# A change to a kernel

A Trainium2 kernel in Tile. Each change is traced through the code before it is run; then its result is given, and at the end why.

## The inputs

From the reference program:

~~~python
D_MODEL = 1024
BATCH = 1
SEQ = 512
DEPTH = 2
HEAD_DIM = 64
BLOCK = 128
A_HEADS = 8
A_KV = 2
WINDOW = 128
B_HEADS = 8
B_KV = 2
GRID_W = 64
C_WIDTH = 512
C_GROUPS = 4
C_GROUP_DIM = C_WIDTH // C_GROUPS
CHUNK = 128
N_BRANCH = 3
BRANCH_WIDTH = 512
ROPE_THETA = 10000.0
MEM_LEN = 256
X_HEADS = 4
X_HEAD_DIM = 128
X_WIDTH = X_HEADS * X_HEAD_DIM
D_FF = 2816
CONV_W = 3
ALPHA = (2 * DEPTH) ** 0.25
BETA = (8 * DEPTH) ** -0.25
LN_EPS = 1e-5
RMS_EPS = 1e-6
A_Q_W = A_HEADS * HEAD_DIM
A_KV_W = A_KV * HEAD_DIM
B_Q_W = B_HEADS * HEAD_DIM
B_KV_W = B_KV * HEAD_DIM
IN_SIZES = (A_Q_W, A_KV_W, A_KV_W, B_Q_W, B_KV_W, B_KV_W, 2 * C_WIDTH, N_BRANCH * D_MODEL)
D_IN = sum(IN_SIZES)
kernel_name = "hybrid_gated_window_axial_gmlp_encoder"
_drawn_inputs = setup_inputs
def setup_inputs(seed: int = 0) -> dict:
    key = jax.random.key(seed)
    ks = jax.random.split(key, 26)
    def nrm(k, shape, scale):
        return jax.random.normal(k, shape, dtype=jnp.float32) * scale
    L = DEPTH
    return {
        "x": nrm(ks[0], (BATCH, SEQ, D_MODEL), 1.0),
        "mem": nrm(ks[1], (BATCH, MEM_LEN, D_MODEL), 1.0),
        "w_in": nrm(ks[2], (L, D_MODEL, D_IN), D_MODEL ** -0.5),
        "b_gate": nrm(ks[3], (L, N_BRANCH * D_MODEL), 0.1),
        "a_sink": nrm(ks[4], (L, A_HEADS), 1.0),
        "b_q_gain": 1.0 + nrm(ks[5], (L, HEAD_DIM), 0.02),
        "b_k_gain": 1.0 + nrm(ks[6], (L, HEAD_DIM), 0.02),
        "c_ln_g": 1.0 + nrm(ks[7], (L, C_WIDTH), 0.02),
        "c_ln_b": nrm(ks[8], (L, C_WIDTH), 0.02),
        "c_ws": nrm(ks[9], (L, C_GROUPS, CHUNK, CHUNK), CHUNK ** -0.5),
        "c_bs": 1.0 + nrm(ks[10], (L, C_GROUPS, CHUNK), 0.02),
        "w_branch": nrm(ks[11], (L, N_BRANCH, BRANCH_WIDTH, D_MODEL), BRANCH_WIDTH ** -0.5),
        "w_mix_out": nrm(ks[12], (L, D_MODEL, D_MODEL), BETA * D_MODEL ** -0.5),
        "ln1_g": 1.0 + nrm(ks[13], (L, D_MODEL), 0.02),
        "ln1_b": nrm(ks[14], (L, D_MODEL), 0.02),
        "x_wq": nrm(ks[15], (L, D_MODEL, X_WIDTH), D_MODEL ** -0.5),
        "x_wkv": nrm(ks[16], (L, D_MODEL, 2 * X_WIDTH), D_MODEL ** -0.5),
        "x_wo": nrm(ks[17], (L, X_WIDTH, D_MODEL), BETA * X_WIDTH ** -0.5),
        "ln2_g": 1.0 + nrm(ks[18], (L, D_MODEL), 0.02),
        "ln2_b": nrm(ks[19], (L, D_MODEL), 0.02),
        "f_w_up": nrm(ks[20], (L, D_MODEL, 2 * D_FF), D_MODEL ** -0.5),
        "f_conv_k": nrm(ks[21], (L, CONV_W, 2 * D_FF), CONV_W ** -0.5),
        "f_conv_b": nrm(ks[22], (L, 2 * D_FF), 0.02),
        "f_w_down": nrm(ks[23], (L, D_FF, D_MODEL), BETA * D_FF ** -0.5),
        "ln3_g": 1.0 + nrm(ks[24], (L, D_MODEL), 0.02),
        "ln3_b": nrm(ks[25], (L, D_MODEL), 0.02),
    }
def setup_inputs(seed=0):
    import zlib
    import numpy as np
    out = dict(_drawn_inputs(seed))
    spreads = {}
    factors = {'b_gate': 5.629,
     'a_sink': 32.198,
     'b_q_gain': 8.0,
     'b_k_gain': 8.0,
     'c_ln_g': 8.0,
     'c_ln_b': 21.757,
     'c_bs': 8.0,
     'f_conv_b': 6.126}
    for name, (base, spread) in spreads.items():
        noise = np.random.default_rng([zlib.crc32(name.encode()), seed]).standard_normal(out[name].shape)
        drawn = base * np.exp(spread * noise) if base else spread * noise
        out[name] = __import__('jax').numpy.asarray(drawn.astype(out[name].dtype))
    for name, factor in factors.items():
        out[name] = (out[name] * factor).astype(out[name].dtype)
    return out
~~~

## The kernel

This version passes the check below. Parts that the changes do not touch are left out, as marked.

~~~python
import math
from contextlib import ExitStack
import numpy as np
import concourse.bass as bass
import concourse.tile as tile
from concourse import mybir
from concourse._compat import with_exitstack
F32 = mybir.dt.float32
F32R = mybir.dt.float32r
AF = mybir.ActivationFunctionType
ALU = mybir.AluOpType
AX = mybir.AxisListType
P = 128
S = 512
NT = S // P
DM = 1024
KD = DM // P
NLAYER = 2
# ... lines 19 to 33 left out
def layer_chunks():
# ... lines 35 to 49 left out
    keys += [("down", c) for c in range(2 * NPAIR // 2)]
# ... lines 51 to 58 left out
class Step:
    def __init__(self, fn, chunks=(), urgent=False):
        self.fn = fn
        self.chunks = list(chunks)
        self.urgent = urgent
@with_exitstack
def encoder_kernel(ctx: ExitStack, tc: tile.TileContext, x_in, xt_in, mem_in, w_in, pp_in, ln_in, cln_in, ws_in, co_in, out):
# ... lines 66 to 68 left out
    wpool = ctx.enter_context(tc.tile_pool(name="wpool", bufs=N_WSLOT))
# ... lines 70 to 76 left out
    ps_t = ctx.enter_context(tc.tile_pool(name="ps_t", bufs=2, space=PSUM))
    X = {}
    xT = cpool.tile([P, NT, 2, KD, P], F32R, name="xT")
    dram = ctx.enter_context(tc.tile_pool(name="dram", bufs=1, space=bass.MemoryType.DRAM))
    x_keep = dram.tile([S, DM], F32, name="x_keep")
    rope = cpool.tile([P, 2, NT, 64], F32, name="rope")
    btab = cpool.tile([P, 4, NT, 64], F32, name="btab")
# ... lines 84 to 89 left out
    def acc_tile(n=512):
        return ps_acc.tile([P, 512], F32, tag="acc", name="acc")
    def pv_tile():
        return ps_pv.tile([P, 512], F32, tag="pv", name="pv")
    def s_tile():
        return ps_s.tile([P, 512], F32, tag="s", name="s")
    def t_tile(dt=F32):
        return ps_t.tile([P, 4, P], dt, tag="t", name="t")
    def big_tile(shape, dt, name):
        return big.tile(shape, dt, tag="big", name=name)
# ... lines 100 to 116 left out
        nc.tensor.matmul(ps, lhsT=lh, rhs=rh, start=first, stop=False)
        nc.tensor.matmul(ps, lhsT=lh, rhs=rl, start=False, stop=False)
        nc.tensor.matmul(ps, lhsT=ll, rhs=rh, start=False, stop=last)
# ... lines 120 to 131 left out
    class Weights:
# ... lines 133 to 138 left out
        def plan(self, steps):
            for i, st in enumerate(steps):
                for key in st.chunks:
                    if key not in self.pos:
                        self.pos[key] = len(self.order)
                        self.order.append(key)
                        self.raw_order += raws_of(key)
                        self.last.append(i)
                        self.first.append(i)
                    else:
                        self.last[self.pos[key]] = i
        def load(self):
            key = self.raw_order[self.nl]
            while self.nl >= self.freed + N_RAW:
                self.late.pop(0)()
            r = wpool.tile([P, 1024], F32, tag="raw", name="raw", bufs=N_RAW)
# ... lines 155 to 158 left out
        def split(self):
# ... lines 160 to 172 left out
            def finish():
                for sl, r in lo:
                    split_lo(t[:, 1, sl], r, t[:, 0, sl])
                for k in last_raws(key):
                    del self.raw[k]
                    self.done.add(k)
# ... lines 179 to 181 left out
            self.late.append(finish)
            self.tiles[j] = t
            self.ns += 1
        def finish_lo(self):
            while self.late:
                self.late.pop(0)()
        def split_sums(self, t, l, c):
# ... lines 189 to 194 left out
            elif i == 1:
                u = kv_p.tile([P, 512], F32, tag="k", name="usum")
                v.tensor_tensor(out=u, in0=ra[:, lo], in1=rb[:, lo], op=ALU.add)
                v.tensor_tensor(out=rb[:, lo], in0=rb[:, lo], in1=rb[:, hi], op=ALU.add)
                parts = [(hi, u), (lo, rb[:, lo])]
            elif i == 2:
                self.finish_lo()
                v.tensor_tensor(out=ra[:, lo], in0=ra[:, lo], in1=rb[:, lo], op=ALU.add)
                v.tensor_tensor(out=ra[:, hi], in0=ra[:, hi], in1=ra[:, lo], op=ALU.add)
# ... lines 204 to 216 left out
        def place(self, key):
            ap = self.apart_of(key)
            if ap is None:
                self.slots.append(self.ns)
                return wpool.tile([P, 2, 1024], F32R, tag="w", name="w")
            if ap[0] not in self.apart:
                self.apart[ap[0]] = big_tile([P, 2, 2, 1024], F32R, "wa")
# ... lines 224 to 232 left out
        def pump(self, step):
# ... lines 234 to 237 left out
            while self.late and (len(self.late) > new or self.first[self.nlo] <= step + 1):
                self.late.pop(0)()
# ... lines 240 to 261 left out
    def proj_fm(ps, key, hf=None):
        w = W.get(key, KD, P)
        ts = slice(0, NT) if hf is None else slice(2 * hf, 2 * hf + 2)
# ... lines 265 to 269 left out
    def xT_step(t):
        def fn():
            for i in range(2):
                pt = t_tile()
                for j in range(4):
                    k = 4 * i + j
                    nc.tensor.transpose(pt[:, j, :], X[0][:, t, k * P:(k + 1) * P], ident)
                evac_T(xT[:, t, 0, 4 * i:4 * i + 4, :], xT[:, t, 1, 4 * i:4 * i + 4, :], pt)
            pump()
        return Step(fn)
    ln_stats = {}
    def residual(t, half, ps):
        xs = X[0][:, t, half * 512:(half + 1) * 512]
        nc.vector.scalar_tensor_tensor(out=xs, in0=xs, scalar=ALPHA, in1=ps, op0=ALU.mult, op1=ALU.add)
# ... lines 284 to 286 left out
    def ln_finish(t, g, b):
        st = ln_stats.pop(t)
# ... lines 289 to 296 left out
        for hf in range(2):
            xt = X[0][:, t, hf * 512:hf * 512 + 512]
            nc.vector.scalar_tensor_tensor(out=xt, in0=xt, scalar=rs, in1=b[hf], op0=ALU.mult, op1=ALU.add)
    def bcast_row(dst, src):
        nc.scalar.dma_start(out=dst, in_=src)
    def load_ln(l, i, tiles=None):
# ... lines 303 to 316 left out
            if nb == 1:
                nc.vector.tensor_tensor(out=o4[:, :, 0, s, :], in0=s4[:, :, 0, 1 - s, :],
                                        in1=n4[:, 0, s, :][:, None, :].to_broadcast([P, nh, w]), op=ALU.mult)
            else:
                nc.vector.tensor_tensor(out=o4[:, :, :, s, :], in0=s4[:, :, :, 1 - s, :],
                                        in1=n4[:, :, s, :][:, None, :, :].to_broadcast([P, nh, nb, w]), op=ALU.mult)
# ... lines 323 to 334 stand in the diff
        last_layer = l == NLAYER - 1
        def params():
            dma = nc.sync if l == 0 else nc.scalar
            dma.dma_start(out=pp, in_=pp_in[l])
            act(hbias, pp[:, PP_GATE:PP_GATE + 24], AF.Copy, scale=0.5)
            cl = kv_p.tile([P, 2, 512], F32, tag="k", name="cln")
            dma.dma_start(out=cl[:, 0, :], in_=cln_in[l, 0].partition_broadcast(P))
            dma.dma_start(out=cl[:, 1, :], in_=cln_in[l, 1].partition_broadcast(P))
            R["cln"] = cl
            wr = p_tile(name="wsraw")
            dma.dma_start(out=wr, in_=ws_in[l])
            ws = kv_p.tile([P, 2, 4, P], F32R, tag="v", name="ws", bufs=2)
            wr3 = wr.rearrange("p (g i) -> p g i", g=4)
# ... lines 348 to 356 stand in the diff
            b4 = base.rearrange("p (c t d) -> p c t d", c=2, t=NT)
            for i in range(4):
                g = pp[:, PP_GAIN + i * 64:PP_GAIN + (i + 1) * 64]
                nc.gpsimd.tensor_tensor(out=btab[:, i], in0=b4[:, i % 2],
# ... lines 361 to 366 stand in the diff
                g = p_tile(name="gv")
                act(g, ps, AF.Gelu)
                st, mv = sm(6, "bn6"), sm(2, "mv")
                nc.vector.bn_stats(out=st, in_=g)
                nc.vector.bn_aggr(out=mv, in_=st)
                ve = sm(1, "ve")
# ... lines 373 to 376 left out
                nc.vector.scalar_tensor_tensor(out=g, in0=g, scalar=rs, in1=R["cln"][:, 1, :],
                                               op0=ALU.mult, op1=ALU.add)
                vc = R["vc"]
                split_hi(vc[:, 0, t, :], g)
                split_lo(vc[:, 1, t, :], g, vc[:, 0, t, :])
            return Step(fn, [K("v", c) for c in range(4)])
        def u_step(t):
            def fn():
                ps = acc_tile()
                proj_tm(ps, [K("u", c) for c in range(4)], 2, 512, t)
                pump()
                act(R["u"][:, t, :], ps, AF.Gelu)
            return Step(fn, [K("u", c) for c in range(4)])
        def sg_step(g):
            def fn():
                ps = pv_tile()
                ws, vc, u = R["ws"], R["vc"], R["u"]
                cs = slice(g * P, (g + 1) * P)
                mm3(ps, ws[:, 0, g, :], ws[:, 1, g, :], vc[:, 0, :, cs], vc[:, 1, :, cs], True, True)
                nc.vector.scalar_tensor_tensor(
                    out=u[:, :, cs], in0=ps.rearrange("p (n c) -> p n c", n=NT),
                    scalar=pp[:, PP_BS + g:PP_BS + g + 1], in1=u[:, :, cs], op0=ALU.add, op1=ALU.mult)
            return Step(fn)
        def tc_step(g):
            def fn():
                if g == 0:
                    R["C"] = big_tile([P, 2, 4, 512], F32R, "brC")
                pt = t_tile()
                for n in range(NT):
                    nc.tensor.transpose(pt[:, n, :], R["u"][:, n, g * P:(g + 1) * P], ident)
                p2 = pt.rearrange("p n c -> p (n c)")
                evac_T(R["C"][:, 0, g, :], R["C"][:, 1, g, :], p2)
                pump()
            return Step(fn)
        def q_step(nm, t):
            chunks = [K(nm + "q", c) for c in range(4)]
            def fn():
                if t == 0:
                    R["qs"] = big_tile([P, NT, 8, 128], F32R, "qs")
                ps = acc_tile()
                proj_tm(ps, chunks, 2, 512, t)
# ... lines 418 to 421 left out
                if nm == "a":
                    rope_rot(t1, t2, s3, rope[:, 0, t, :], rope[:, 1, t, :], 8, 32)
                    nc.gpsimd.tensor_tensor(out=t1, in0=t1, in1=t2, op=ALU.add)
                else:
                    rs = rms(s3, p_tile((P, 8, 64), name="rtn"), 8)
                    rope_rot(t1, t2, s3, btab[:, 0, t, :], btab[:, 1, t, :], 8, 16)
                    nc.gpsimd.tensor_tensor(out=t1, in0=t1, in1=t2, op=ALU.add)
# ... lines 429 to 432 left out
            return Step(fn, chunks)
        def rms(src, tmp, nh):
            act(tmp, src, AF.Square)
            ss = sm(nh, "ss%d" % nh)
            nc.vector.tensor_reduce(out=ss, in_=tmp, axis=AX.X, op=ALU.add)
            nc.vector.tensor_scalar(out=ss, in0=ss, scalar1=1.0 / 64, scalar2=RMS_EPS, op0=ALU.mult, op1=ALU.add)
            return rstd_of(ss, nh, "rs%d" % nh)[:, :, None].to_broadcast([P, nh, 64])
        def qT_step(nm, t):
            def fn():
                if t == 0:
                    R["Q"] = big_tile([P, 8, S], F32R, "Q")
                for i in range(2):
                    pt = t_tile(F32R)
                    for j in range(4):
                        nc.tensor.transpose(pt[:, j, :], R["qs"][:, t, 4 * i + j, :], ident_r)
                    dst = R["Q"][:, 4 * i:4 * i + 4, t * P:(t + 1) * P]
                    if i == 0:
                        split_hi(dst, pt.bitcast(F32))
                    else:
                        nc.vector.tensor_copy(dst, pt.bitcast(F32))
                pump()
            return Step(fn)
        def kv_step(nm, t):
            chunks = [K(nm + "kv", c) for c in range(2)]
            def fn():
                if t == 0:
                    R["V"] = kv_p.tile([P, NT, 2, 128], F32R, tag="v", name="V", bufs=2)
                acc = acc_tile()
                ps = acc[:, 0:256]
                proj_tm(ps, chunks, 4, 256, t)
# ... lines 463 to 470 left out
                if nm == "a":
                    rope_rot(t1, t2, s3, rope[:, 0, t, :], rope[:, 1, t, :], 2, 32)
                    nc.vector.tensor_tensor(out=t1, in0=t1, in1=t2, op=ALU.add)
                else:
                    rs = rms(s3, tk[:, 2], 2)
                    rope_rot(t1, t2, s3, btab[:, 2, t, :], btab[:, 3, t, :], 2, 16)
                    nc.vector.tensor_tensor(out=t1, in0=t1, in1=t2, op=ALU.add)
# ... lines 478 to 483 left out
            return Step(fn, chunks)
        def kT_step(t):
            def fn():
                if t == 0:
                    R["Kt"] = kv_p.tile([P, 4, S], F32R, tag="k", name="Kt")
                ks = R.pop(("ks", t))
                pt = t_tile(F32R)
                for i in range(4):
                    nc.tensor.transpose(pt[:, i, :], ks[:, i // 2, i % 2].rearrange("p a d -> p (a d)"), ident_r)
                nc.vector.tensor_copy(R["Kt"][:, :, t * P:(t + 1) * P], pt.bitcast(F32))
                pump()
            return Step(fn)
        def a_keys(q):
            return max(0, q - 1), min(NT - 1, q + 1)
        def aS_step(u):
            def fn():
# ... lines 500 to 503 left out
                for qi in range(2):
# ... lines 505 to 514 left out
                    nc.vector.tensor_tensor_reduce(out=pm, in0=ps, in1=mask[:, m0:m0 + w], op0=ALU.add, op1=ALU.max,
                                                   scale=1.0, scalar=-3e38, accum_out=mx[:, qi:qi + 1])
                    pr_t.append(pm)
                sink = pp[:, PP_SINK + h:PP_SINK + h + 1]
                nm = sm(2, "nm")
                nc.vector.tensor_scalar(out=nm, in0=mx, scalar1=sink, scalar2=-1.0, op0=ALU.max, op1=ALU.mult)
                es, ss = sm(2, "es"), sm(2, "ssum")
                for qi in range(2):
                    act(pr_t[qi], pr_t[qi], AF.Exp, bias=nm[:, qi:qi + 1], accum_out=ss[:, qi:qi + 1])
                act(es, nm, AF.Exp, bias=sink)
                nc.vector.tensor_tensor(out=ss, in0=ss, in1=es, op=ALU.add)
                rs = sm(2, "rsm")
                nc.vector.reciprocal(rs, ss)
                for qi in range(2):
                    nc.gpsimd.tensor_scalar(out=pr_t[qi], in0=pr_t[qi], scalar1=rs[:, qi:qi + 1], scalar2=0.0,
                                            op0=ALU.mult, op1=ALU.add)
                R["P", u] = pr_t
            return Step(fn, urgent=True)
        def aT_step(u):
            def fn():
                if u == 0:
                    R["PT"] = big_tile([P, 2, 10, P], F32R, "PTa")
                PT = R["PT"]
                pr = u % 2
                pr_t = R.pop(("P", u))
                for qi in range(2):
                    q = 2 * pr + qi
                    k0, k1 = a_keys(q)
                    nb = k1 - k0 + 1
                    pt = t_tile()
                    for i in range(nb):
                        nc.tensor.transpose(pt[:, i, :], pr_t[qi][:, i * P:(i + 1) * P], ident)
                    b0 = (0, 1, 4, 7)[q]
                    sl = slice(b0, b0 + 2 * nb - 1, 2)
                    evac_T(PT[:, 0, sl, :], PT[:, 1, sl, :], pt[:, 0:nb, :])
            return Step(fn, urgent=True)
        def evac_pv(nm, h, ps):
            b = 64 * (h % 2)
            if h == 0:
                R[nm] = big_tile([P, 2, 4, 512], F32R, "br" + nm)
# ... lines 555 to 558 left out
            nc.vector.tensor_tensor(out=o[b:b + 64, :], in0=ps[0:64, :], in1=o[b:b + 64, :], op=ALU.add)
            if h % 2 == 1:
                br = R[nm]
                evac_T(br[:, 0, h // 2, :], br[:, 1, h // 2, :], o)
        def aPV_step(h):
            def fn():
                ps = pv_tile()
                PT = R["PT"]
                base = (0, 2, 5, 8)
                n = 0
                for kt in range(NT):
                    q0, q1 = a_keys(kt)
                    nq = q1 - q0 + 1
                    for hl in range(2):
                        nc.tensor.matmul(ps[:, q0 * P:(q1 + 1) * P], lhsT=R["V"][:, kt, h // 4, :],
                                         rhs=PT[:, hl, base[kt]:base[kt] + nq, :],
                                         start=n == 0, stop=n == 7, skip_group_check=True)
                        n += 1
                evac_pv("A", h, ps)
            return Step(fn, urgent=True)
        def bS_step(u):
            def fn():
                h, pr = u // 2, u % 2
                kv = h // 4
                nm, ss = sm(2, "nm"), sm(2, "ssum")
                pr_t = []
                for qi in range(2):
# ... lines 586 to 590 left out
                    nc.vector.tensor_reduce(out=nm[:, qi:qi + 1], in_=ps, axis=AX.X, op=ALU.max, negate=True)
                    pm = pm_slot(2 * u + qi)
                    act(pm, ps, AF.Exp, bias=nm[:, qi:qi + 1], accum_out=ss[:, qi:qi + 1])
                    pr_t.append(pm)
                rs = sm(2, "rsm")
                nc.vector.reciprocal(rs, ss)
                for qi in range(2):
                    nc.gpsimd.tensor_scalar(out=pr_t[qi], in0=pr_t[qi], scalar1=rs[:, qi:qi + 1], scalar2=0.0,
                                            op0=ALU.mult, op1=ALU.add)
                R["P", u] = pr_t
            return Step(fn, urgent=True)
        def bT_step(u):
            def fn():
                if u == 0:
                    R["PT"] = big_tile([P, 2, 2, NT, 256], F32R, "PTb")
                PT = R["PT"][:, u % 2]
                pr_t = R.pop(("P", u))
                for qi in range(2):
                    pt = t_tile()
                    for i in range(NT):
                        nc.tensor.transpose(pt[:, i, :], pr_t[qi][:, i * P:(i + 1) * P], ident)
                    sl = slice(qi * P, (qi + 1) * P)
                    evac_T(PT[:, 0, :, sl], PT[:, 1, :, sl], pt)
            return Step(fn, urgent=True)
        def bPV_step(u):
            def fn():
                h, pr = u // 2, u % 2
                if pr == 0:
                    R["pv"] = pv_tile()
                ps = R["pv"][:, pr * 256:(pr + 1) * 256]
                PT = R["PT"][:, u % 2]
                for kt in range(NT):
                    for hl in range(2):
                        nc.tensor.matmul(ps, lhsT=R["V"][:, kt, h // 4, :], rhs=PT[:, hl, kt, :],
                                         start=kt == 0 and hl == 0, stop=kt == NT - 1 and hl == 1,
                                         skip_group_check=True)
                if pr == 1:
                    evac_pv("B", h, R.pop("pv"))
            return Step(fn, urgent=True)
        def ring():
            if "ring" not in R:
                R["ring"] = big_tile([P, 8, 512], F32, "ring")
# ... lines 633 to 637 left out
        def gate_step(n, m):
            i = n * 8 + m
            def fn():
                ps = acc_tile()
                proj_fm(ps, K("gate", i))
                pump()
                tg = tg_slot(n, m)
                act(tg, ps, AF.Tanh, bias=hbias[:, i:i + 1], scale=0.5)
                R["tg", n, m] = tg
            return Step(fn, [K("gate", i)])
        def br_step(n, m, stage):
            key = K("br", n * 4 + m // 2)
            def fn():
                ps = acc_tile()
# ... lines 652 to 657 left out
                tg = R.pop(("tg", n, m))
                if stage == 0:
                    if m == 0:
                        R["mg"] = big_tile([P, KD, S], F32, "mg")
                    nc.vector.scalar_tensor_tensor(out=R["mg"][:, m, :], in0=tg, scalar=1.0, in1=ps,
                                                   op0=ALU.add, op1=ALU.mult)
                    return
                mg = R["mg"][:, m, :]
                nc.vector.scalar_tensor_tensor(out=tg, in0=tg, scalar=1.0, in1=ps, op0=ALU.add, op1=ALU.mult)
                nc.gpsimd.tensor_tensor(out=mg, in0=mg, in1=tg, op=ALU.add)
                if stage == 2:
                    if m == 0:
                        R["mh"] = big_tile([P, KD, S], F32R, "mh")
                        R["ml"] = big_tile([P, KD, S], F32R, "ml")
                    split_hi(R["mh"][:, m, :], mg, scale=0.5)
                    split_lo(R["ml"][:, m, :], mg, R["mh"][:, m, :], scale=0.5)
            return Step(fn, [key])
        def load_x():
            X[0] = big_tile([P, NT, DM], F32, "x")
            src = x_in if l == 0 else x_keep
            for t in range(NT):
                nc.scalar.dma_start(out=X[0][:, t, :], in_=src[t * P:(t + 1) * P, :])
        def fillers(n, stage):
            f = []
            for m in range(8):
                f.append(gate_step(n, m))
                f.append(br_step(n, m, stage))
            return f
        def mix_step(half, t):
            chunks = [K("mix", half * 4 + c) for c in range(4)]
            def fn():
                if half == 0 and t == 0:
                    R["ln"] = load_ln(l, 0)
                ps = acc_tile()
                sl = slice(t * P, (t + 1) * P)
                for k in range(KD):
                    w = W.get(chunks[k // 2], 2, 512)
                    mm3(ps, R["mh"][:, k, sl], R["ml"][:, k, sl], w[:, 0, k % 2, :], w[:, 1, k % 2, :],
                        k == 0, k == KD - 1)
                pump()
                residual(t, half, ps)
                if half == 1:
                    ln_finish(t, *R["ln"])
            return Step(fn, chunks)
        def memT_step():
            def fn():
                R["memT"] = big_tile([P, 2, KD, NMEM], F32R, "memT")
                R["mkv"] = big_tile([P, 2, 2, 1024], F32R, "mkv")
                mr = kv_p.tile([P, KD, NMEM], F32, tag="k", name="memr")
                nc.scalar.dma_start(out=mr, in_=mem_in)
                for i in range(2):
                    sl = slice(4 * i, 4 * i + 4)
                    evac_T(R["memT"][:, 0, sl, :], R["memT"][:, 1, sl, :], mr[:, sl, :])
                pump()
            return Step(fn)
        def mk_step(h):
            key = K("mk", h)
            def fn():
                acc = acc_tile()
                ps = acc[:, 0:NMEM]
                w = W.get(key, KD, P)
                for k in range(KD):
                    mm3(ps, w[:, 0, k, :], w[:, 1, k, :], R["memT"][:, 0, k, :], R["memT"][:, 1, k, :],
                        k == 0, k == KD - 1)
                pump()
                mk = R["mkv"][:, 0].rearrange("p s (h m) -> p s h m", h=4)
                evac_T(mk[:, 0, h, :], mk[:, 1, h, :], ps)
            return Step(fn, [key])
        def mv_step(kt):
            chunks = [K("mv", c) for c in range(4)]
            def fn():
                ps = acc_tile()
                sl = slice(kt * P, (kt + 1) * P)
                for k in range(KD):
                    w = W.get(chunks[k // 2], 2, 512)
                    mm3(ps, R["memT"][:, 0, k, sl], R["memT"][:, 1, k, sl], w[:, 0, k % 2, :], w[:, 1, k % 2, :],
                        k == 0, k == KD - 1)
                pump()
                mv = R["mkv"][:, 1].rearrange("p s (t d) -> p s t d", t=2)
                evac_T(mv[:, 0, kt, :], mv[:, 1, kt, :], ps)
            return Step(fn, chunks)
        def wq_step(h, hf=None):
            key = K("wq", h)
            def fn():
                if h == 0 and hf != 1:
                    R["qT"] = big_tile([P, 2, 4, S], F32R, "qT")
                if hf != 1:
                    R["wqp", h] = acc_tile()
                ps = R["wqp", h]
                if hf is None:
                    proj_fm(ps, key)
                else:
                    proj_fm(ps[:, hf * 256:(hf + 1) * 256], key, hf)
                pump()
                if hf == 0:
                    return
                qT = R["qT"]
                split_hi(qT[:, 0, h, :], ps, scale=XSCALE)
                split_lo(qT[:, 1, h, :], ps, qT[:, 0, h, :], scale=XSCALE)
            return Step(fn, [key])
        def xS_step(h):
            def fn():
                qT = R["qT"]
                mk = R["mkv"][:, 0].rearrange("p s (h m) -> p s h m", h=4)
                nm, ss = sm(4, "nm4"), sm(4, "ss4")
                pr_t = []
                for i in range(2):
# ... lines 765 to 772 left out
                    nc.vector.tensor_reduce(out=nm[:, 2 * i:2 * i + 2], in_=ps, axis=AX.X, op=ALU.max, negate=True)
                    pm = p_tile((P, 2, NMEM), name="pmx")
                    for qi in range(2):
                        q = 2 * i + qi
                        act(pm[:, qi, :], ps[:, qi, :], AF.Exp, bias=nm[:, q:q + 1], accum_out=ss[:, q:q + 1])
                    pr_t.append(pm)
                rs = sm(4, "rs4")
                nc.vector.reciprocal(rs, ss)
                for q in range(4):
                    pm = pr_t[q // 2][:, q % 2, :]
                    nc.gpsimd.tensor_scalar(out=pm, in0=pm, scalar1=rs[:, q:q + 1], scalar2=0.0,
                                            op0=ALU.mult, op1=ALU.add)
                R["PX", h] = pr_t
                pump()
            return Step(fn)
        def xT_att_step(h):
            def fn():
                if h % 2 == 0:
                    R["PTx", h // 2] = big_tile([P, 2, 2, 2, S], F32R, "PTx")
                PT = R["PTx", h // 2][:, h % 2]
                pr_t = R.pop(("PX", h))
                for i in range(2):
                    pt = t_tile().rearrange("p (k q) c -> p k q c", k=2)
                    for qi in range(2):
                        for kt in range(2):
                            nc.tensor.transpose(pt[:, kt, qi, :], pr_t[i][:, qi, kt * P:(kt + 1) * P], ident)
                    p3 = pt.rearrange("p k q c -> p k (q c)")
                    sl = slice(i * 256, (i + 1) * 256)
                    evac_T(PT[:, 0, :, sl], PT[:, 1, :, sl], p3)
                pump()
            return Step(fn)
        def xPV_step(h):
            def fn():
                if h == 0:
                    R["oT"] = big_tile([P, 2, 4, S], F32R, "oT")
                ps = pv_tile() if h % 3 == 0 else s_tile()
                mv = R["mkv"][:, 1].rearrange("p s (t d) -> p s t d", t=2)
                PT = R["PTx", h // 2][:, h % 2]
                cs = slice(h * P, (h + 1) * P)
                for kt in range(2):
                    mm3(ps, mv[:, 0, kt, cs], mv[:, 1, kt, cs], PT[:, 0, kt, :], PT[:, 1, kt, :], kt == 0, kt == 1)
# ... lines 814 to 825 stand in the diff
                    w = W.get(chunks[half * 2 + k // 2], 2, 512)
# ... lines 827 to 836 stand in the diff
            return R["g", j // 8][:, j % 8, :]
        def gs_view(k):
            if k < 4:
                i, tl = k, "gs0"
            elif k < 12:
                return gs_xT(k - 4)
            else:
                i, tl = (k - 12) % 4, "gs%d" % (1 + (k - 12) // 4)
            if tl not in R:
                R[tl] = big_tile([P, 4, 2, S], F32R, "gs")
# ... lines 847 to 853 left out
        def conv(i, ps):
# ... lines 855 to 857 left out
            nc.vector.scalar_tensor_tensor(out=c[:, 1:S], in0=ps[:, 0:S - 1], scalar=kk(0), in1=c[:, 1:S],
                                           op0=ALU.mult, op1=ALU.add)
            nc.vector.scalar_tensor_tensor(out=c[:, 0:S - 1], in0=ps[:, 1:S], scalar=kk(2), in1=c[:, 0:S - 1],
                                           op0=ALU.mult, op1=ALU.add)
            return c
        def up_post(j, part, ps):
# ... lines 864 to 867 left out
            else:
                c = conv(NPAIR + j, ps)
                ca = R.pop(("ca", j))
                nc.vector.tensor_tensor(out=g_view(j), in0=ca, in1=c, op=ALU.mult)
        def xf():
            if "xf" not in R:
                R["xf"] = big_tile([P, KD, S], F32, "xf")
            return R["xf"]
        def xf_step(t):
            def fn():
                in_order(nc.vector.tensor_tensor(out=xf()[:, :, t * P:(t + 1) * P], in0=xT[:, t, 0].bitcast(F32),
                                                 in1=xT[:, t, 1].bitcast(F32), op=ALU.add))
            return Step(fn)
        def sums_step(i):
            def fn():
                f = R["xf"]
                a11, a12, a21, a22 = [f[:, 4 * k:4 * k + 4, 256 * s:256 * s + 256] for s in range(2) for k in range(2)]
                if i == 0:
                    R["S31"] = big_tile([P, 2, 2, 4, 256], F32R, "S31")
                    R["S24"] = big_tile([P, 2, 2, 4, 256], F32R, "S24")
                o, x, y, op, nm = [(a22, a21, a22, ALU.subtract, "S31"), (a21, a11, a21, ALU.subtract, "S31"),
                                   (a11, a22, a11, ALU.subtract, "S24"), (a12, a12, a11, ALU.add, "S24")][i]
                in_order(nc.vector.tensor_tensor(out=o, in0=x, in1=y, op=op))
                v = R[nm][:, (1, 0, 0, 1)[i]]
                split_hi(v[:, 0], o)
                split_lo(v[:, 1], o, v[:, 0])
                if i == 3:
                    R.pop("xf")
            return Step(fn)
        def up7_steps(j):
            def key(i):
                return K("us", j * US_PARTS + i)
            def plain(sh, kh):
                return lambda s, k: xT[:, 2 * sh:2 * sh + 2, s, 4 * kh + k, :]
            def summed(nm, i):
                return lambda s, k: R[nm][:, i, s, k, :]
# ... lines 904 to 912 left out
            def s0():
                R["p7", j] = acc_tile(), t_tile().rearrange("p a b -> p (a b)")
# ... lines 915 to 919 left out
                nc.vector.tensor_tensor(out=h[:, 0, lo], in0=ab[:, hi], in1=h[:, 0, lo], op=ALU.add)
# ... lines 921 to 935 left out
            def s3():
                (ab, cd), h = R.pop(("p7", j)), R.pop(("h7", j))
                product(cd[:, hi], 3, 0, summed("S24", 1), False, True)
                nc.vector.tensor_tensor(out=h[:, 0, hi], in0=cd[:, lo], in1=h[:, 1, lo], op=ALU.add)
# ... lines 940 to 943 left out
            return [Step(fn, [key(i)]) for i, fn in enumerate((s0, s1, s2, s3))]
        def up_half_step(j, part, hf):
            key = K("up", part * NPAIR + j)
            def fn():
                if hf == 0:
                    R["uph", j, part] = pv_tile() if (j, part) == (0, 0) else acc_tile()
                ps = R["uph", j, part]
                proj_fm(ps[:, hf * 256:(hf + 1) * 256], key, hf)
                pump()
                if hf == 1:
                    up_post(j, part, R.pop(("uph", j, part)))
            return Step(fn, [key])
        def up_step(j, part):
            key = K("up", part * NPAIR + j)
            def fn():
                ps = acc_tile()
                proj_fm(ps, key)
                pump()
                up_post(j, part, ps)
            return Step(fn, [key])
        def down_mm(half, c, t, ps):
            w = W.get(K("down", half * 11 + c), 2, 512)
# ... lines 966 to 970 left out
        NTAIL = 4
        def down_k_step(half, c):
            def fn():
                if c == 0:
                    if half == 0:
                        R["dn", 0] = [s_tile(), s_tile(), pv_tile(), acc_tile()]
                        gt = kv_p.tile([P, DM], F32, tag="v", name="ln3g", bufs=2)
                        bt = [p_tile(name="ln3b") for _ in range(2)]
                        R["ln"] = load_ln(l, 2, ([gt[:, :512], gt[:, 512:]], bt))
                    else:
                        R["dn", 1] = [acc_tile() for _ in range(2)] + [
                            t_tile().rearrange("p a b -> p (a b)") for _ in range(2)]
                if half == 0:
                    for k in range(2 * c + 2, min(2 * c + 4, NPAIR)):
                        gs_make(k)
                for t in range(NT):
                    down_mm(half, c, t, R["dn", half][t])
                pump()
                if half == 0 and c == 10:
                    for t in range(NT):
                        residual(t, 0, R["dn", 0][t])
            return Step(fn, [K("down", half * 11 + c)])
        def down_t_step(t):
            cs = range(11 - NTAIL, 11)
            def fn():
# ... lines 996 to 1001 stand in the diff
                    nc.scalar.dma_start(out=x_keep[t * P:(t + 1) * P, :], in_=X[0][:, t, :])
                else:
# ... lines 1004 to 1010 stand in the diff
            for t in range(NT):
                st(v_step(t))
        else:
            st(v_step(0))
# ... lines 1015 to 1020 stand in the diff
            st(u_step(t))
        add(btables)
        for t in range(NT):
            st(q_step("a", t))
            if t < 2:
# ... lines 1026 to 1032 left out
        fC, fA, fB = fillers(2, 0), fillers(0, 1), fillers(1, 2)
        for nm, fl in (("a", fC), ("b", fA)):
            if nm == "b":
# ... lines 1036 to 1044 left out
            for t in range(NT):
                st(kv_step(nm, t))
                if t == 0:
                    st(qT_step(nm, 3))
                else:
                    st(kT_step(t - 1))
            st(fl.pop(0))
# ... lines 1052 to 1059 stand in the diff
                if nm == "a" and u >= 3 and u % 2 == 1:
                    st(aPV_step((u - 3) // 2))
                if nm == "b" and u >= 2:
                    st(bPV_step(u - 2))
                if u >= 1:
                    st(T_(u - 1))
            for f in fl:
                st(f)
        gB = [f for f in fB[0::2]]
        pB = [f for f in fB[1::2]]
        fB = [gB[2]]
        for m in range(8):
            fB.append(pB[m])
            if m + 3 < 8:
                fB.append(gB[m + 3])
        st(gB[0])
        st(bPV_step(14))
# ... lines 1077 to 1086 stand in the diff
            st(f)
        for t in range(NT):
            if t == 0:
                st(memT_step())
            st(mix_step(0, t))
        st(mix_step(1, 0))
        st(mix_step(1, 1))
        st(mix_step(1, 2))
        st(xT_step(0))
        st(mix_step(1, 3))
        st(xT_step(1))
        st(mk_step(0))
        st(mk_step(1))
        st(xT_step(2))
# ... lines 1101 to 1104 left out
        st(xT_step(3))
# ... lines 1106 to 1115 left out
        st(xS_step(3))
        st(mv_step(1))
        st(xT_att_step(2))
        W.open[l, "up"] = len(steps)
        st(xPV_step(0))
        st(xT_att_step(3))
# ... lines 1122 to 1140 stand in the diff
        for i in range(4):
            st(up_step(2 + i // 2, i % 2))
            st(sums_step(i))
        between = [up_step(j, part) for j in range(4, NPAIR - 1) if j not in SEVEN for part in range(2)]
        for j in SEVEN:
            s7 = up7_steps(j)
            for s_ in s7[:1] + between[:1] + s7[1:]:
                st(s_)
            between = between[1:]
        st(up_step(NPAIR - 1, 0))
        add(lambda: [gs_make(k) for k in range(2)])
        st(up_step(NPAIR - 1, 1))
# ... lines 1153 to 1168 stand in the diff
    with tc.manual_schedule(engines={mybir.EngineType.SP}):
        idle = p_tile(name="idle")
        nc.vector.memset(idle, 0.0)
        zero, ps = idle.bitcast(mybir.dt.bfloat16), s_tile()
        for _ in range(N_IDLE):
            nc.tensor.matmul(ps, lhsT=zero[:, 0:P], rhs=zero[:, 0:512], start=True, stop=True)
        nc.vector.memset(mhalf, -0.5)
        xr = big_tile([P, NT, DM], F32, "xraw")
# ... lines 1177 to 1185 left out
        for t in range(1, NT):
# ... lines 1187 to 1191 left out
        load_xt(NT - 1)
        split_xt(NT - 1)
# ... lines 1194 to 1196 left out
        nc.sync.dma_start(out=rope, in_=co_in[:, CO_ROPE:CO_ROPE + 512].rearrange("p (c t d) -> p c t d", c=2, t=NT))
# ... lines 1198 to 1206 left out
def _pack_weights(d):
# ... lines 1208 to 1215 left out
    for l in range(NLAYER):
# ... lines 1217 to 1239 left out
        put("down", np.concatenate([tm(w, 0, 512, 2), tm(w, 512, 512, 2)]))
# ... lines 1241 to 1253 left out
def _constants():
# ... lines 1255 to 1265 left out
    tabs = np.stack([a.reshape(NT, P, 64).transpose(1, 0, 2) for a in (ca, sa, cb, sb)], 1)
# ... lines 1267 to 1271 left out
def kernel(**inputs):
# ... lines 1273 to 1276 left out
    ins = {
        "x": np.ascontiguousarray(d["x"].reshape(S, DM)),
        "xt": np.ascontiguousarray(d["x"].reshape(NT, P, KD, P).transpose(0, 3, 2, 1)).reshape(NT, P, DM),
# ... lines 1280 to 1289 left out
    for name, a in ins.items():
        arrays[f"in_{name}_dram"] = a
        args.append(nc.dram_tensor(f"in_{name}_dram", a.shape, mybir.dt.from_np(a.dtype), kind="ExternalInput").ap())
    args.append(nc.dram_tensor("out_0_dram", (S, DM), F32, kind="ExternalOutput").ap())
# ... lines 1294 to 1297 left out
~~~

## The check

Each version is built for the chip and then run in the instruction-level simulator with its race detector on. The run must end, and the outputs must be finite and agree with the reference within bounds. A version can fail by a data race, a semaphore race, a deadlock, NaN or inf, wrong values, a read of memory that it has not written, or a refusal by the build. The simulator fills memory that was never written with NaN and refuses most reads of bytes that still belong to an earlier tile. Tile gives a tile its slot at its first write; tiles of one tag take their slots in the order in which the code first writes them, while other ready work may be reordered; a deadlock over slots is found when the kernel is built. The race detector takes semaphore waits and drains, with what follows from them, as order. Queue order serves between TensorE's matmuls and transposes, except in the row-tile case below; on another engine it does not order a compute instruction's write after an earlier compute instruction's read, whatever the distance. It also counts as data races, when nothing orders them, two engines on one PSUM bank and 32-partition quadrant, reads included; two matmuls from different row tiles of one tiling mode into one bank and quadrant; and two Pool instructions in which different Q7 cores both read or both write the same 16 partitions, the cores being counted from each operand's start partition. A wait on an engine's compute instruction covers its earlier compute instructions. Most reads of SBUF or PSUM bytes last written under another tensor's name are refused, padding included.

## Change 1, to the kernel above

~~~diff
--- before.py
+++ after.py
@@ -323,12 +323,13 @@
     steps = []
     def add(fn, chunks=()):
         steps.append(Step(fn, chunks))
-    pe_order = []
-    def pe_in_order():
-        pe_order.append(tc.manual_schedule(engines={mybir.EngineType.PE}))
-        pe_order[-1].__enter__()
-    def pe_free():
-        pe_order.pop().__exit__(None, None, None)
+    ordered, hooks = [], {}
+    def in_order_from_here():
+        ET = mybir.EngineType
+        ordered.append(tc.manual_schedule(engines={ET.PE, ET.DVE, ET.Activation}))
+        ordered[-1].__enter__()
+    def free_from_here():
+        ordered.pop().__exit__(None, None, None)
     def layer(l):
         K = lambda kind, c: (l, kind, c)
         R = {}
@@ -348,9 +349,10 @@
             split_hi(ws[:, 0], wr3)
             split_lo(ws[:, 1], wr3, ws[:, 0])
             R["ws"] = ws
-            R["vc"] = big_tile([P, 2, NT, 512], F32R, "vc")
-            R["u"] = big_tile([P, NT, 512], F32, "u")
-        add(params)
+        if l == 0:
+            add(params)
+        else:
+            hooks["params", l] = params
         def btables():
             base = p_tile(name="ropeb")
             nc.scalar.dma_start(out=base, in_=co_in[:, CO_ROPE + 512:CO_ROPE + 1024])
@@ -361,6 +363,9 @@
                                         in1=g[:, None, :].to_broadcast([P, NT, 64]), op=ALU.mult)
         def v_step(t):
             def fn():
+                if t == 0:
+                    R["vc"] = big_tile([P, 2, NT, 512], F32R, "vc")
+                    R["u"] = big_tile([P, NT, 512], F32, "u")
                 ps = acc_tile()
                 proj_tm(ps, [K("v", c) for c in range(4)], 2, 512, t)
                 pump()
@@ -814,12 +819,12 @@
                 evac_T(R["oT"][:, 0, h, :], R["oT"][:, 1, h, :], ps)
                 pump()
             return Step(fn)
-        def wo_step(t):
+        def wo_mm_step(t):
             chunks = [K("wo", c) for c in range(4)]
             def fn():
                 if t == 0:
                     R["ln"] = load_ln(l, 1)
-                ps = [acc_tile(), acc_tile()]
+                ps = R["wops", t] = [acc_tile() if (2 * t + i) % 4 else pv_tile() for i in range(2)]
                 sl = slice(t * P, (t + 1) * P)
                 oT = R["oT"]
                 for half, k in [(0, 0), (0, 1), (0, 2), (1, 0), (1, 1), (1, 2), (0, 3), (1, 3)]:
@@ -827,10 +832,14 @@
                     mm3(ps[half], oT[:, 0, k, sl], oT[:, 1, k, sl], w[:, 0, k % 2, :], w[:, 1, k % 2, :],
                         k == 0, k == 3)
                 pump()
+            return Step(fn, chunks)
+        def wo_ln_step(t):
+            def fn():
+                ps = R.pop(("wops", t))
                 for half in range(2):
                     residual(t, half, ps[half])
                 ln_finish(t, *R["ln"])
-            return Step(fn, chunks)
+            return Step(fn)
         def g_view(j):
             if ("g", j // 8) not in R:
                 R["g", j // 8] = big_tile([P, 8, S], F32, "g")
@@ -996,6 +1005,9 @@
                 for c in cs:
                     down_mm(1, c, t, R["dn", 1][t])
                 pump()
+            return Step(fn, [K("down", 11 + c) for c in cs])
+        def down_ln_step(t):
+            def fn():
                 residual(t, 1, R["dn", 1][t])
                 ln_finish(t, *R["ln"])
                 if not last_layer:
@@ -1004,7 +1016,7 @@
                     for hf in range(2):
                         sl = slice(hf * 512, hf * 512 + 512)
                         nc.sync.dma_start(out=out[t * P:(t + 1) * P, sl], in_=X[0][:, t, sl])
-            return Step(fn, [K("down", 11 + c) for c in cs])
+            return Step(fn)
         def st(s):
             steps.append(s)
         if l == 0:
@@ -1015,6 +1027,7 @@
             st(xT_step(2))
             st(v_step(1))
             st(xT_step(3))
+            add(free_from_here)
             st(v_step(2))
             st(v_step(3))
         for t in range(NT):
@@ -1052,8 +1065,6 @@
             st(kT_step(3))
             S_, T_ = (aS_step, aT_step) if nm == "a" else (bS_step, bT_step)
             for u in range(16):
-                if nm == "b" and u == 14:
-                    add(pe_in_order)
                 st(S_(u))
                 if fl:
                     st(fl.pop(0))
@@ -1077,10 +1088,7 @@
         st(bT_step(15))
         st(gB[1])
         st(bPV_step(15))
-        for f in fB[:2]:
-            st(f)
-        add(pe_free)
-        for f in fB[2:6]:
+        for f in fB[:6]:
             st(f)
         add(load_x)
         for f in fB[6:]:
@@ -1122,19 +1130,24 @@
         st(xPV_step(1))
         st(xPV_step(2))
         st(xPV_step(3))
-        st(wo_step(0))
-        st(wo_step(1))
-        st(wo_step(2))
+        add(in_order_from_here)
+        for t in range(3):
+            st(wo_mm_step(t))
+            if t < 2:
+                st(wo_ln_step(t))
         st(xT_step(0))
-        st(wo_step(3))
         st(xT_step(1))
+        st(wo_ln_step(2))
+        st(wo_mm_step(3))
+        st(wo_ln_step(3))
         first = [(0, 0), (0, 1), (1, 0), (1, 1)]
         for i, (j, part) in enumerate(first):
             st(up_half_step(j, part, 0))
             if i == 1:
                 st(xT_step(2))
+        st(xT_step(3))
+        add(free_from_here)
         W.hold[l] = len(steps)
-        st(xT_step(3))
         for t, (j, part) in enumerate(first):
             st(up_half_step(j, part, 1))
             st(xf_step(t))
@@ -1153,16 +1166,25 @@
         for c in range(11):
             st(down_k_step(0, c))
         W.open[l + 1, "v"] = len(steps)
+        if not last_layer:
+            add(lambda: hooks["params", l + 1]())
         for c in range(11 - NTAIL):
             st(down_k_step(1, c))
-        st(down_t_step(0))
-        st(down_t_step(1))
-        st(down_t_step(2))
-        if not last_layer:
+        if last_layer:
+            for t in range(NT):
+                st(down_t_step(t))
+                st(down_ln_step(t))
+        else:
+            add(in_order_from_here)
+            for t in range(3):
+                st(down_t_step(t))
+                if t < 2:
+                    st(down_ln_step(t))
             st(xT_step(0))
-        st(down_t_step(3))
-        if not last_layer:
             st(xT_step(1))
+            st(down_ln_step(2))
+            st(down_t_step(3))
+            st(down_ln_step(3))
     for l in range(NLAYER):
         layer(l)
     W.plan(steps)
~~~

### Trace

1. Hunks in order.
 - Helpers: `pe_in_order`/`pe_free` become `in_order_from_here`/`free_from_here`, which fix program order on PE, DVE and Activation. A dict `hooks` is new.
 - `params`: layer 1's copy is stored in `hooks`. The `vc` and `u` calls (tag "big") leave it.
 - `v_step`: makes `vc` and `u` at t == 0.
 - `wo_step`: split into `wo_mm_step` (tiles in `R["wops", t]`, tags "acc" and "pv") and `wo_ln_step`.
 - `down_t_step`: split. `down_ln_step` takes the residual, the norm and the stores.
 - Layer start: `free_from_here` after `xT_step(3)` in the else branch.
 - The b branch loses its PE-ordered region.
 - Cross-attention tail: an ordered region from `wo_mm_step(0)` to the second `xT_step(3)`, with its steps reordered.
 - Layer tail: the `params` hook before `down_k_step(1, c)`. Layer 0 gets an ordered region from `down_t_step(0)` into layer 1.

2. Do the regions pair up? In each layer, `add(in_order_from_here)` before the wo loop meets `add(free_from_here)` after `st(xT_step(3))`. At the end of layer 0 another one opens, inside `else:` of `if last_layer`. It is closed in layer 1, because the start branch is `if l == 0: ... else: st(v_step(0)) ... add(free_from_here)`. That makes three enters, three exits, and a list never popped empty.

3. Is the hook defined when it is called? `for l in range(NLAYER): layer(l)` builds all step lists before they run, so `hooks["params", 1]` is set by the time layer 0's lambda is executed. The closure holds layer 1's `R`, where `v_step` looks up `R["cln"]`. `vc` and `u` are created at t == 0 of `v_step`, ahead of the `split_hi(vc[:, 0, t, :], g)` write and of `u_step`. Every name has a writer first.

4. Does the early layer 1 `params` overwrite something layer 0 still reads? It writes `pp` and `hbias`. The printed readers of layer 0 are the gate bias, the sinks, `PP_BS` and `PP_GAIN`, all in earlier steps; the head of `conv` is left out, but conv runs only in up steps, which precede the down steps. Tag "v" with `bufs=2` then holds `ln3g` and `ws`: two tiles, since the b branch's `V` ended long before. The bufs of tag "k" and of the p tiles are left out, so no sum is formed there.

5. PSUM in the wo region. `(2 * t + i) % 4` gives t=0: pv, acc; t=1: acc, acc; t=2: pv, acc; t=3: acc, acc. Could in-order engines starve for a slot? `wo_ln_step(0)` comes before `wo_mm_step(1)`, and `wo_ln_step(1)` before `wo_mm_step(2)`, so in code order at most one pair is held. While pair 2 is held, `xT_step(0)` and `xT_step(1)` use only tag "t", which has nothing else in it here. `wo_ln_step(2)` then frees pair 2 before `wo_mm_step(3)`. The half steps that follow want one pv and three acc, all free after `wo_ln_step(3)`; the passing version needed those three at once too, because its four hf=0 steps precede all hf=1 steps. No cycle in this region.

6. Do inserted steps without a pump leave a low half unwritten? `wo_ln_step` has neither chunks nor a pump. The wo chunks are the same four for every t and are first needed by `wo_mm_step(0)`, so `wo_ln_step` does not stand before their first use. `W.get` is left out, so nothing more is claimed.

7. PSUM in the tail of layer 0. `R["dn", 1] = [acc_tile() for _ in range(2)] + [t_tile()... for _ in range(2)]`: entries 2 and 3 carry tag "t". The pool is `tc.tile_pool(name="ps_t", bufs=2, space=PSUM)`, and `t_tile` passes no bufs of its own. Each tile is 4 × 128 × 4 = 2048 bytes, one bank by the Trainium skill on PSUM. From `down_k_step(1, 0)` on, both slots are taken.

8. Running the new order: 
 - `down_t_step(0)`, `down_ln_step(0)`: entry 0 (acc) is read and released.
 - `down_t_step(1)`, `down_ln_step(1)`: entry 1 (acc) is released.
 - `down_t_step(2)`: matmuls into entry 2 (t slot). Its reader `residual(t, 1, R["dn", 1][t])` now sits in `down_ln_step(2)`.
 - `xT_step(0)`: `pt = t_tile()`, with a first write by `nc.tensor.transpose(pt[:, j, :], ...)`. Slots in use: entry 2 (unread) and entry 3 (its remaining matmuls come in `down_t_step(3)`). None is free.
 - `xT_step(1)`, then `down_ln_step(2)`, then `down_t_step(3)` and `down_ln_step(3)`.

9. Question: can `down_ln_step(2)` run ahead and free entry 2's slot? Before the change it could: `residual` was inside `down_t_step(2)`, ahead of `xT_step(0)`, so that in code order entry 3 alone was held, and no region fixed DVE order here. Now the region fixes DVE order. `residual` is `nc.vector.scalar_tensor_tensor`, on DVE, and stands after the `evac_T` of both transpose steps. `evac_T` has its body left out, but it fills the hi and lo halves from `pt`; the lo half needs source and hi together as two tensors, and the Trainium skill on PSUM says GpSimd cannot access it, so this subtraction with a PSUM input belongs to DVE, ACT having no second tensor input in its `func(scale * in + bias)` form. The DVE queue thus has evac of `xT_step(0)` before residual 2.

10. The cycle: the transpose of `xT_step(0)` waits for a "t" slot; the slot of entry 2 waits for residual 2 on DVE; residual 2 waits behind the evacuation in DVE order; the evacuation waits for the transpose. The other slot offers no exit: entry 3's last matmuls in `down_t_step(3)` stand behind the same transposes in PE order, and its residual is later still.

11. Does step 5's region share this? There the held tiles are acc and pv while the transposes use "t", so the same step order is harmless. In the last layer each `down_ln_step(t)` follows its `down_t_step(t)` directly, with no transposes, so only layer 0's tail is struck. The later `v_step(0)` and `xT_step(2)` are never reached.

12. Weighing: regions pair, new names are written first, and the wo region has banks to spare. In layer 0's tail three tiles need two "t" slots under an order that puts the release after the request. This depends on no timing and would show while slots are assigned, before any data could race. The forecast is a deadlock found at the build; the remaining doubt is the unseen body of `evac_T`.

Verdict before the run: it deadlocks (chance of passing: 5 in 100).

### Result

The version deadlocked.

~~~text
DeadlockException: Deadlock detected!
Tile raw_8154 (needed by I-8155, InstDMACopy from kernel.py::156) is waiting for a slot of tag 'raw' (without tag= or offset=, a tile's tag is its name) of pool 'wpool' (bufs=4); all of that tag's slots are held by raw_7942, raw_7944, raw_7973, raw_8146.
Tile t_8075 (needed by I-8076, InstMatmult from kernel.py::276) is waiting for a slot of tag 't' (without tag= or offset=, a tile's tag is its name) of pool 'ps_t' (bufs=2); all of that tag's slots are held by t_7752, t_7753.
If the tiles on a line above must be live at the same time, raise bufs= for their tag or give some of them another tag.
  line 1316, in kernel: with _tile.TileContext(nc, schedule_with_timeline_sim=True) as tc:
~~~

## Trying a fix

Steps 7 to 10 found it: t_8075 is the transpose's tile in `xT_step(0)`; t_7752 and t_7753 are likely entries 2 and 3 of `R["dn", 1]`. The raw_8154 line likely follows from the jam. Entries in tag "s" keep the new order; no other printed region repeats this.

~~~diff
--- before.py
+++ after.py
@@ -989,5 +989,5 @@
                     else:
                         R["dn", 1] = [acc_tile() for _ in range(2)] + [
-                            t_tile().rearrange("p a b -> p (a b)") for _ in range(2)]
+                            s_tile() for _ in range(2)]
                 if half == 0:
                     for k in range(2 * c + 2, min(2 * c + 4, NPAIR)):
~~~

Both "t" slots are now free for the transposes before `down_ln_step(2)`. Tag "s" holds two tiles in `R["dn", 0]` at once, so it has two slots, and their `residual` reads come at c == 10, before the new tiles' first writes. No scores run until after the region. The PSUM total is unchanged. What remains is a hidden fault: the raw or weight slots under the fixed order, or the early `params` tiles in pools whose bufs are left out. Chance of passing: 82 in 100.

The patched version passed the check.

The run confirms that tag "s" can carry entries 2 and 3 under the fixed order; the patched version was not run on a chip. The patch cures the fault and keeps the change whole. It gives up an overlap: these entries' first matmuls now wait for the `residual` reads of `R["dn", 0]`. The `bufs` of tag "s" is left out: its two live tiles show at least two slots, and PSUM's eight banks, of which "t" takes two, "pv" at least one and "acc" at least three, leave no room for a third. Moving `down_ln_step(2)` ahead of `xT_step(0)` is another place, untested. Tying the "raw" line to the jam was a guess.

## Why change 1 failed

The rule, from the code and the message: under a fixed order, a slot's release must not stand behind a request that needs it. In the kernel before the change, `residual` sat inside `down_t_step(2)`, ahead of `xT_step(0)`, and no region fixed DVE order here, so it could free one "t" slot for the transposes.

On a chip. The build stops while the instructions are being ordered, so no program exists and nothing reaches a chip.

The trace in hindsight. The trace's forecast was right, and steps 7 to 10 decided it. The message and the passing run of the patched version, which takes entries 2 and 3 out of tag "t" and keeps the step order, bear this out. Step 9 rested on the left-out body of `evac_T` and argued DVE from the operand rules; the deadlock fits that reading without naming the engine. The trace did not foresee the "raw" line, which is gone with no edit to the weight loading.

To carry over. When a change fixes engine order and moves a PSUM tile's last reader later, count that tag's slots at each request in between and, where all of them are held, check that a release can come before the request under the fixed order.
